# A change to a kernel

A Trainium2 kernel in raw Bass. Each change is traced through the code before it is run; then its result is given, and at the end why.

## The inputs

From the reference program:

~~~python
D_MODEL = 1024
BATCH = 1
SEQ = 512
DEPTH = 1
CHUNK = 64
Q_BLOCK = 128
ROPE_THETA = 10000.0
NORM_EPS = 1e-6
DA_HEADS = 4
DA_QK_DIM = 64
DA_V_DIM = 2 * DA_QK_DIM
DA_WIDTH = DA_HEADS * DA_V_DIM
HG_HEADS = 4
HG_DIM = 128
HG_WIDTH = HG_HEADS * HG_DIM
RW_HEADS = 8
RW_DIM = 64
RW_WIDTH = RW_HEADS * RW_DIM
RW_DECAY_LORA = 64
RW_A_LORA = 64
RW_V_LORA = 32
RW_GATE_LORA = 128
RW_GN_EPS = 64e-5
RW_COLS = (RW_WIDTH, RW_WIDTH, RW_WIDTH, RW_DECAY_LORA, RW_A_LORA, RW_GATE_LORA)
RW_SHIFT_WIDTH = sum(RW_COLS)
RW_SPLIT_IDX = tuple(np.cumsum(RW_COLS)[:-1].tolist())
N_BRANCHES = 3
FFN_HIDDEN = -(-8 * D_MODEL // (3 * 256)) * 256
ADA_WIDTH = 6 * D_MODEL
COL_SIZES = (
    2 * DA_HEADS * DA_QK_DIM, 2 * DA_HEADS * DA_QK_DIM, DA_WIDTH,
    HG_WIDTH, HG_WIDTH, HG_WIDTH, HG_WIDTH,
    RW_SHIFT_WIDTH,
    N_BRANCHES * D_MODEL,
)
IN_COLS = sum(COL_SIZES)
SPLIT_IDX = tuple(np.cumsum(COL_SIZES)[:-1].tolist())
~~~

The reference program's inputs, by name, type and shape:

~~~text
x: float32 [1, 512, 1024]
c: float32 [1, 1024]
positions: int32 [1, 512]
ada_w: float32 [1, 1024, 6144]
ada_b: float32 [1, 6144]
norm_mix_w: float32 [1, 1024]
norm_ffn_w: float32 [1, 1024]
w_in: float32 [1, 1024, 8448]
da_lambda: float32 [1, 4, 64]
da_subln_w: float32 [1, 128]
hg_lb: float32 [1, 512]
hg_norm_w: float32 [1, 128]
rw_mu: float32 [1, 1792]
rw_w0: float32 [1, 512]
rw_w2: float32 [1, 64, 512]
rw_a0: float32 [1, 512]
rw_a2: float32 [1, 64, 512]
rw_g2: float32 [1, 128, 512]
rw_k_k: float32 [1, 512]
rw_k_a: float32 [1, 512]
rw_r_k: float32 [1, 8, 64]
rw_gn_w: float32 [1, 512]
rw_gn_b: float32 [1, 512]
rw_v0: float32 [0, 512]
rw_v1: float32 [0, 512, 32]
rw_v2: float32 [0, 32, 512]
w_branch_a: float32 [1, 512, 1024]
w_branch_b: float32 [1, 512, 1024]
w_branch_c: float32 [1, 512, 1024]
w_out: float32 [1, 1024, 1024]
ffn_w_in: float32 [1, 1024, 5632]
ffn_w_out: float32 [1, 2816, 1024]
final_norm_w: float32 [1024]
~~~

## The kernel

This version passes the check below. Parts that the changes do not touch are left out, as marked.

~~~python
from contextlib import ExitStack
import concourse.bass as bass
from concourse import mybir
F32 = mybir.dt.float32
F32R = mybir.dt.float32r
U8 = mybir.dt.uint8
I32 = mybir.dt.int32
ALU = mybir.AluOpType
ACT = mybir.ActivationFunctionType
AX_X = mybir.AxisListType.X
P = 128
D = 1024
T = 512
KC = D // P
TB = T // P
# ... lines 16 to 23 left out
LEVELS = 7
RW_LEVELS = 6
PAIRS = T // P
DA_Q, DA_K, DA_V, HG_F, HG_I, HG_Q, HG_G, RW_U, GATES = 0, 512, 1024, 1536, 2048, 2560, 3072, 3584, 5376
# ... lines 28 to 30 left out
C_ID, C_PERM, C_ONES, C_BLK, C_MASK, C_MA, C_MB, C_ID64 = 0, 128, 256, 384, 512, 768, 896, 1024
C_FREQ, C_EPS, C_GEPS, C_HPI, C_SEL, C_SELT = 1088, 1089, 1090, 1091, 1092, 1124
NCONST = C_SELT + 512
EARLY = [
    [("rw lora", 2), ("rw kk", 2), ("rw kn", 4)] + [(("rw sums", n), 4) for n in range(3)]
    + [("rw pro", 2)] + [(("rw lev", i), 1) for i in range(1, RW_LEVELS - 1)]
# ... lines 37 to 49 stand in the diff
        end = total + sum(n for _, n in places)
        for name, n in places:
            if name == place:
                return number, total, end
            total += n
    raise KeyError(place)
def panels_before(part):
    parts = early_parts()
    return parts[part][0] if part < len(parts) else N_EARLY // 2
ADA = (0, 4, 1, 5, 2, 6, 3, 7) + tuple(range(12, 20)) + tuple(range(8, 12)) + tuple(range(20, 24))
RAW = 3
RING = 2
BANKS = 8
def panel_stream(w_in, ada_w, wbr, w_out, f_in, f_out):
    def stationary(w, col, kc=KC):
        return w.rearrange("(k p) n -> p k n", p=P)[:, 0:kc, col:col + 256]
    def moving(w, half, col):
        return w.rearrange("(k p) n -> p k n", p=P)[:, 4 * half:4 * half + 4, col:col + 512]
    out = [("ada", stationary(ada_w, 256 * n)) for n in ADA[:8]]
    late = [("ada", stationary(ada_w, 256 * n)) for n in ADA[8:]]
    for n in range(7):
# ... lines 71 to 84 stand in the diff
        out.append(("w", stationary(f_in, 256 * j)))
        if late:
            out.append(late.pop(0))
        out.append(("w", stationary(f_in, FFN + 256 * j)))
    fo = f_out.rearrange("(k p) n -> p k n", p=P)
    out += [("w", fo[:, 2 * j:2 * j + 2, :]) for j in range(FFN // 256)]
    assert not late
    return out
class Banks:
    def __init__(self):
        self.of, self.count, self.next, self.used = {}, [0] * BANKS, 0, BANKS
    def rotate(self, n):
        self.used, self.next = n, 0
    def add(self, *name, bank=None):
        if bank is None:
            bank = self.next
            self.next = (bank + 1) % self.used
        self.of[name] = (bank, self.count[bank])
        self.count[bank] += 1
def bank_plan():
    b = Banks()
    b.add("vectors")
    for q in range(4):
        b.add("ada", q)
        b.add("ada", 4 + q)
        b.add("h", 0, 2 * q)
# ... lines 111 to 121 stand in the diff
    for n in range(7):
        b.add("rw", 2 * n)
        b.add("rw", 2 * n + 1)
        late_ada()
# ... lines 126 to 135 left out
    def inverse_start(n):
        b.add("rw v", n)
        for ab in range(2):
            for g in range(2):
                b.add("rw sc", n, ab, g)
# ... lines 141 to 145 left out
    def level(n, i):
        if i < RW_LEVELS - 1:
            b.add("rw p", n, i)
        b.add("rw pt", n, i)
# ... lines 150 to 153 left out
    for c in range(PAIRS):
        last = c == PAIRS - 1
        b.add("rw kb", c, 0)
        b.add("rw o", c, bank=4 + c % 2)
# ... lines 158 to 186 left out
    for tb in range(TB):
        b.add("hg v", tb, bank=4 + tb)
    early(1)
    b.rotate(6)
    for lev in range(LEVELS + 1):
        for c in range(TB):
            b.add("hg sc", lev, c)
    for c in range(TB):
        b.add("hg tok", c)
# ... lines 196 to 198 left out
    for h in range(4):
        b.add("hg ss", h)
    b.rotate(8)
# ... lines 202 to 222 stand in the diff
            for m in range(2):
                b.add("branch", j, g, m)
    for n in range(2):
        for tb in range(TB):
# ... lines 227 to 229 left out
    for j in range(FFN // 256):
        for which in range(2):
            for m in range(2):
                b.add("ffn", j, which, m)
            if which == 0:
                late_ada()
    for tb in range(TB):
        for n in range(2):
            b.add("down", tb, n)
    assert not late
    return b
# ... lines 241 to 249 stand in the diff
    for j in range(FFN // 256):
        ends += [("bank", ("ffn", j, which, 1)) for which in range(2)]
    ends += [("down k", 2 * j + 2) for j in range(FFN // 256)]
    return ends
def build(nc, x, ada_w, w_in, wba, wbb, wbc, w_out, f_in, f_out, w2, a2, g2,
          vecs, consts, levels, gate_b, final_w, lam, positions, out):
    panels = panel_stream(w_in, ada_w, (wba, wbb, wbc), w_out, f_in, f_out)
    plan = bank_plan()
    with ExitStack() as ctx:
# ... lines 259 to 265 left out
        cst = sb("cst", [P, NCONST])
        lev_mask = sb("lev_mask", [P, 2 * LEVELS + 1, P], U8)
# ... lines 268 to 274 left out
        gate_row = sb("gate_row", [P, 2, D])
        ada_acc = sb("ada_acc", [P, 2, 2, 256])
        stage = gate_row[:, 1, :].rearrange("p (s t) -> p s t", s=2)
        early_out = nc.dram_tensor("early_out", (N_EARLY, P, T), F32, kind="Internal").ap()
# ... lines 279 to 287 left out
        x_in = at("x_in", 0, [P, TB, D])
        x_norm = at("x_norm", 16, [P, TB, D])
        h_tmp = at("h_tmp", 32, [P, 2, T])
        lev_f32 = at("lev_f32", 40, [P, 2 * LEVELS + 1, P])
# ... lines 292 to 314 left out
        UV = [[at(f"UV{p}{ab}", 24 + 4 * p + 2 * ab, [P, T]) for ab in range(2)] for p in range(2)]
        SC = [[at(f"SC{p}{ab}", 40 + 8 * p + 4 * ab, [P, 8, P]) for ab in range(2)] for p in range(2)]
# ... lines 317 to 336 left out
        qk = at("qk", 48, [P, 2, 4, T])
        v_tok = at("v_tok", 64, [P, TB, T])
        cos_sin = gate_row[:, 0, :].rearrange("p (s t) -> p s t", s=2)
        rot = at("rot", 76, [P, 4, T])
# ... lines 341 to 348 left out
        sg = [at("sg0", 0, [P, 3, 2, T]), at("sg1", 48, [P, 3, 2, T])]
# ... lines 350 to 363 left out
        bank_full = [ctx.enter_context(nc.semaphore(f"bank{b}_full")) for b in range(BANKS)]
        bank_free = [ctx.enter_context(nc.semaphore(f"bank{b}_free")) for b in range(BANKS)]
# ... lines 366 to 377 left out
        s_da_lo = sem("da_lo")
# ... lines 379 to 449 left out
        s_gates_in = [sem("gates_in0"), sem("gates_in1")]
# ... lines 451 to 465 left out
        def full(*use):
            bank, k = plan.of[use]
            return bank_full[bank], k + 1
        def free_sem(*use):
            return bank_free[plan.of[use][0]]
        def freed(*use):
            bank, k = plan.of[use]
            return bank_free[bank], k + 1
        weights = [n for n, (kind, _) in enumerate(panels) if kind == "w"]
        ends = panel_ends()
        assert len(ends) == len(weights)
        def slot_released(eng, m):
# ... lines 478 to 480 left out
            else:
                eng.wait_ge({"panel used": s_panel_used, "down k": s_down_k}[kind], what)
# ... lines 483 to 490 left out
        def split_by(place):
            number, part, end_ = stretch(place)
# ... lines 493 to 510 left out
        HALF = (slice(0, 64), slice(64, 128))
# ... lines 512 to 520 left out
        def _(sp):
            sp.dma_start(vrow[:, :], vecs).then_inc(s_vectors_in, 16)
            sp.dma_start(cst[:, :], consts).then_inc(s_constants_in, 16)
            for n, (kind, src) in enumerate(panels):
# ... lines 525 to 530 left out
        def _(pool):
# ... lines 532 to 535 left out
            def gate_bias(g):
                pool.dma_start(gate_row[:, g, :], gate_b[3 * D * g + 2 * D:3 * D * g + 3 * D].rearrange(
                    "(a n) -> a n", a=1).to_broadcast([P, D])).then_inc(s_gate_bias_in, 16)
# ... lines 539 to 544 left out
            for rows in HALF:
                nc.gpsimd.tensor_copy(lev64[rows, :, :], lev_f32[rows, 0:2 * RW_LEVELS, rows]).then_inc(s_masks, 1)
# ... lines 547 to 552 left out
            def reload(dst, u, n, arrived):
                pool.wait_ge(*spilled(u + n - 2))
                pool.wait_ge(*spilled(u + n - 1))
                pool.dma_start(dst, early_out[u:u + n].rearrange("u p t -> p u t")).then_inc(arrived, 16)
            for c in range(PAIRS):
                if c >= 2:
                    pool.wait_ge(*full("rw o", c - 2))
                for ab in range(2):
                    nc.gpsimd.memset(UV[c % 2][ab][HALF[1 - ab], :], 0.0).then_inc(s_rw_zero, 1)
                    pool.wait_ge(s_rw_zero, up(s_rw_zero))
            pool.wait_ge(*full("rw o", PAIRS - 1))
            reload(Z[:, :, :], E_Z, 4, s_z_in)
            reload(Hg[:, :, :], E_HG, 4, s_hg_in)
            pool.wait_ge(*freed("rw bv", 3))
            reload(Hq[:, :, :], E_HQ, 4, s_hq_in)
            pool.wait_ge(s_hg_k_left, 1)
            pool.wait_ge(*full("hg o", TB - 1))
# ... lines 570 to 583 stand in the diff
            pool.wait_ge(s_x1_ready, 2 * TB)
            pool.dma_start(final_row[:, :], final_w.rearrange("(a n) -> a n", a=1).to_broadcast([P, D])
# ... lines 586 to 591 left out
        def _(act):
            do = nc.scalar.activation
            split_next = [0]
            def split_hi():
                m = split_next[0]
                split_next[0] += 1
                if m >= len(weights):
                    return
                src = loaded(act, weights[m])
                if m >= RING:
                    slot_released(act, m - RING)
                do(whi[:, m % RING, 0:src.shape[1]], src, ACT.Copy).then_inc(s_panel_hi, 1)
                act.wait_ge(s_panel_hi, up(s_panel_hi))
            evicted = [0]
            def early(place):
                for part in early_parts()[:stretch(place)[1]]:
                    u = evicted[0]
                    if part[1] != u or not part[5]:
                        continue
                    evicted[0] += 1
                    act.wait_ge(*full("early", u))
                    if u >= 2:
                        act.wait_ge(*spilled(u - 2))
                    do(stage[:, u % 2, :], bank_of("early", u)[:, :], ACT.Copy).then_inc(free_sem("early", u), 1)
                    act.wait_ge(*freed("early", u))
                    act.dma_start(early_out[u], stage[:, u % 2, :]).then_inc(s_spilled[u % 2], 16)
                while split_next[0] < split_by(place):
                    split_hi()
            def norm(k, src, dst):
                for tb in range(TB):
# ... lines 622 to 627 left out
                    do(col(RSTD + tb), col(SS + tb), ACT.Sqrt, scale=1.0 / D, bias=cst[:, C_EPS:C_EPS + 1])\
# ... lines 629 to 695 left out
            def take_values(n):
                act.wait_ge(*full("rw v", n))
                ps = bank_of("rw v", n)
                do(UV[n % 2][0][HALF[0], :], ps[HALF[0], :], ACT.Copy).then_inc(s_rw_values, 1)
                act.wait_ge(s_rw_values, up(s_rw_values))
                do(UV[n % 2][1][HALF[1], :], ps[HALF[1], :], ACT.Copy).then_inc(free_sem("rw v", n), 1)
# ... lines 702 to 724 left out
            def take_u(c, ab):
                new = HALF[1 - ab]
# ... lines 727 to 737 left out
            for i in range(1, RW_LEVELS):
                take_t(0, i)
                if i < RW_LEVELS - 1:
                    early(("rw lev", i))
# ... lines 742 to 783 left out
            for c in range(4):
                act.wait_ge(*full("rw var", c))
                ps = bank_of("rw var", c)
                do(epi[:, c, :], ps[:, :], ACT.Ln, scale=1.0 / 64, bias=cst[:, C_GEPS:C_GEPS + 1])\
                    .then_inc(free_sem("rw var", c), 1)
                act.wait_ge(*freed("rw var", c))
# ... lines 790 to 799 stand in the diff
            act.wait_ge(s_hg_neg_abs, 1)
            do(q_lev[:, :, :], Hk[:, :, :], ACT.Exp).then_inc(s_act_step, 1)
# ... lines 802 to 807 left out
            split_hi()
# ... lines 809 to 821 left out
            for i in range(LEVELS):
# ... lines 823 to 827 left out
                early(("hg sc", i + 1))
            act.wait_ge(s_hg_lev, LEVELS)
            do(Z[:, :, :], Hb[:, :, :], ACT.Exp).then_inc(s_hg_e_b, 1)
            act.wait_ge(s_hg_e_b, up(s_hg_e_b))
            early("hg past")
            early("hg left")
# ... lines 834 to 836 left out
            for c in range(TB):
                early(("hg tok", c))
                act.wait_ge(*full("hg tok", c))
                ps = bank_of("hg tok", c)
                do(k_tok[:, :], ps[:, :], ACT.Copy).then_inc(free_sem("hg tok", c), 1)
                act.wait_ge(*freed("hg tok", c))
# ... lines 843 to 849 left out
            early("hg ss")
            for h in range(4):
                act.wait_ge(*full("hg ss", h))
                ps = bank_of("hg ss", h)
# ... lines 854 to 868 stand in the diff
                do(v_tok[:, tb, :], ps[:, :], ACT.Copy).then_inc(free_sem("da v", tb), 1)
                act.wait_ge(*freed("da v", tb))
# ... lines 871 to 878 stand in the diff
                        if t_ >= 3:
                            act.wait_ge(*full("da pt", t_ - 3))
# ... lines 881 to 884 left out
                if 1 <= t_ <= 4 * TB:
                    n = ((t_ - 1) % TB + 1) * P
                    act.wait_ge(*full("da pt", t_ - 1))
# ... lines 888 to 893 stand in the diff
                    act.wait_ge(*full("da o", h))
                    ps = bank_of("da o", h)
# ... lines 896 to 899 left out
                elif h >= 0 and t_ % 4 == 2:
                    act.wait_ge(*full("da ss", h))
                    ps = bank_of("da ss", h)
                    do(att2[:, :], ps[:, :], ACT.Ln, scale=1.0 / P, bias=cst[:, C_EPS:C_EPS + 1])\
                        .then_inc(free_sem("da ss", h), 1)
                    act.wait_ge(*freed("da ss", h))
                    do(att2[:, :], att2[:, :], ACT.Exp, scale=-0.5).then_inc(s_da_rstd, 1)
                    act.wait_ge(s_da_rstd, up(s_da_rstd))
                h = t_ // 4 - 2
                if h >= 0 and t_ % 4 == 0:
# ... lines 910 to 915 stand in the diff
                split_hi()
                act.wait_ge(s_gates_in[j % 2], 16 * (j // 2 + 1))
                do(sg[j % 2][:, :, :, :], sg[j % 2][:, :, :, :], ACT.Sigmoid).then_inc(s_gated, 1)
# ... lines 919 to 923 left out
            for n in range(4):
                split_hi()
            norm(1, x1, x1_norm)
            for j in range(FFN // 256):
                for which in range(2):
                    split_hi()
# ... lines 930 to 937 left out
            for j in range(FFN // 256):
# ... lines 939 to 944 left out
                split_hi()
            for tb in range(TB):
# ... lines 947 to 949 left out
                do(col(RSTD + tb), col(SS + tb), ACT.Sqrt, scale=1.0 / D, bias=cst[:, C_EPS:C_EPS + 1])\
                    .then_inc(s_rms, 1)
                act.wait_ge(s_rms, up(s_rms))
            assert split_next[0] >= len(weights), (split_next, len(weights))
        @block.vector
        def _(dve):
            v = nc.vector
            stream_next, split_next, taken = [0], [0], [0]
# ... lines 958 to 965 left out
            def ada_sum(n, i):
                src = loaded(dve, i).rearrange("p (k n) -> p k n", k=KC)
                if ADA.index(n) >= 2:
                    dve.wait_ge(*full("ada", ADA[ADA.index(n) - 2]))
                for k in range(KC):
# ... lines 971 to 974 left out
                    elif k < KC - 1:
# ... lines 976 to 982 left out
            def ada_out(n):
                dve.wait_ge(*full("ada", n))
                ps = bank_of("ada", n)
                section = n // 4
                if section in (2, 5):
                    dve.wait_ge(s_gate_bias_in, 16 * (1 + section // 3))
                    row = gate_row[:, section // 3, (n % 4) * 256:(n % 4) * 256 + 256]
                    tt(row, ps[:, 0:256], row, ALU.add).then_inc(free_sem("ada", n), 1)
                    dve.wait_ge(*freed("ada", n))
                else:
                    tt(ada_cols[:, 2 * n:2 * n + 2], ps[:, 0:2], vc[:, V_ADAB + 2 * n:V_ADAB + 2 * n + 2], ALU.add)\
                        .then_inc(free_sem("ada", n), 1)
                    dve.wait_ge(*freed("ada", n))
            def take_panel():
                m = split_next[0]
                split_next[0] += 1
                if m >= len(weights):
                    return
                i = weights[m]
                src = loaded(dve, i)
                dve.wait_ge(s_panel_hi, m + 1)
                n = src.shape[1]
                tt(wlo[:, m % RING, 0:n], src, whi[:, m % RING, 0:n].bitcast(F32), ALU.subtract)\
                    .then_inc(s_panel_taken, 1)
                dve.wait_ge(s_panel_taken, up(s_panel_taken))
                if i + 1 < len(panels) and panels[i + 1][0] == "ada":
                    late_sum(i + 1)
            def late_sum(i):
                ada_sum(ADA[8 + taken[0]], i)
                taken[0] += 1
            def early(place):
                while split_next[0] < split_by(place):
                    take_panel()
# ... lines 1016 to 1077 left out
                        .then_inc(free_sem("rw", b), 1)
# ... lines 1079 to 1149 left out
            def angles(x_):
                dst = ang[:, x_, :]
                if x_:
# ... lines 1153 to 1155 left out
                    ts(ang[:, 2, :], ang[:, 2, :], cst[:, C_FREQ:C_FREQ + 1], ALU.mult).then_inc(s_dve_step, 1)
# ... lines 1157 to 1176 left out
            def begin_inverse(n):
# ... lines 1178 to 1181 left out
                for ab in range(2):
                    for g in range(2):
                        dve.wait_ge(*full("rw sc", n, ab, g))
                        ps = bank_of("rw sc", n, ab, g)
                        mask = cst[:, C_MASK + P * ab:C_MASK + P * ab + P]
                        tt(SC[n % 2][ab][:, 4 * g:4 * g + 4, :], four(ps[:, :]), bcast(mask.unsqueeze(1), P, 4, P), ALU.mult)\
                            .then_inc(free_sem("rw sc", n, ab, g), 1)
                        dve.wait_ge(*freed("rw sc", n, ab, g))
# ... lines 1190 to 1197 left out
            def level(n, i):
# ... lines 1199 to 1203 left out
                dve.wait_ge(*full("rw pt", n, i))
                v.copy_predicated(XT[n % 2][:, :, :], lmask(i, 1), by_chunk(bank_of("rw pt", n, i)[:, :]))\
                    .then_inc(free_sem("rw pt", n, i), 1)
                dve.wait_ge(*freed("rw pt", n, i))
# ... lines 1208 to 1217 left out
            for i in range(1, RW_LEVELS):
                level(0, i)
                if i < RW_LEVELS - 1:
                    early(("rw lev", i))
            for c in range(PAIRS - 1):
                if c == 0:
                    angles(1)
                elif c == 1:
# ... lines 1226 to 1270 left out
            for c in range(4):
                ts(o_rows(c), o_rows(c), vc[:, V_GNW + c:V_GNW + c + 1], ALU.mult, vc[:, V_GNB + c:V_GNB + c + 1], ALU.add)\
# ... lines 1273 to 1278 stand in the diff
                dve.wait_ge(*full("rw g", c))
                ps = bank_of("rw g", c)
                tt(by_chunk(epi2[:, c, :]), o_rows(c), by_chunk(ps[:, :]), ALU.mult).then_inc(free_sem("rw g", c), 1)
                dve.wait_ge(*freed("rw g", c))
# ... lines 1283 to 1289 stand in the diff
            stt(Hk[:, :, :], Z[:, :, :], -1.0, Z[:, :, :], ALU.mult, ALU.min).then_inc(s_hg_neg_abs, 1)
            dve.wait_ge(s_hg_neg_abs, up(s_hg_neg_abs))
# ... lines 1292 to 1296 left out
            take_panel()
# ... lines 1298 to 1320 left out
            def gather(lev, mask):
                for c in range(TB):
                    dve.wait_ge(*full("hg sc", lev, c))
                    ps = bank_of("hg sc", lev, c)
                    v.copy_predicated(ST[:, c, :, :], bcast(mask.unsqueeze(1), P, 4, P), four(ps[:, :]))\
                        .then_inc(free_sem("hg sc", lev, c), 1)
                    dve.wait_ge(*freed("hg sc", lev, c))
            for i in range(LEVELS):
# ... lines 1329 to 1332 left out
                if i == 0:
                    dve.wait_ge(s_hg_key, 1)
                    gather(0, lev_mask[:, 2 * LEVELS, :])
# ... lines 1336 to 1344 left out
                early(("hg sc", i + 1))
            gather(LEVELS, lev_mask[:, 2 * LEVELS - 1, :])
# ... lines 1347 to 1352 left out
            early("hg past")
            early("hg left")
# ... lines 1355 to 1358 left out
            for c in range(TB - 1):
                early(("hg tok", c))
# ... lines 1361 to 1371 left out
                    v.tensor_copy(Hs[:, 0, 0:2], Hs[:, 0, 0:2]).then_inc(free_sem("hg s", c), 1)
                    dve.wait_ge(*freed("hg s", c))
# ... lines 1374 to 1379 stand in the diff
                tt(q_lev[:, h, :], q_lev[:, h, :], Z[:, h, :], ALU.mult).then_inc(s_dve_step, 1)
                dve.wait_ge(s_dve_step, up(s_dve_step))
# ... lines 1382 to 1384 left out
            for h in range(4):
                dve.wait_ge(s_hg_hi, h + 1)
# ... lines 1387 to 1393 stand in the diff
                ps = bank_of("da rot", n)
                x_ = qk[:, n // 4, n % 4, :]
                tt(rot[:, n % 4, :], ps[:, :], cos_sin[:, 1, :], ALU.mult).then_inc(free_sem("da rot", n), 1)
                dve.wait_ge(*freed("da rot", n))
                tt(x_, x_, cos_sin[:, 0, :], ALU.mult).then_inc(s_dve_step, 1)
                dve.wait_ge(s_dve_step, up(s_dve_step))
                tt(x_, x_, rot[:, n % 4, :], ALU.add).then_inc(s_roped, 1)
                dve.wait_ge(s_roped, up(s_roped))
            ada_out(19)
            for t_ in range(4 * TB + 5):
                if t_ % 4 == 0 and 4 <= t_ <= 4 * TB:
                    ada_out(7 + t_ // 4)
                if 1 <= t_ <= 4 * TB:
                    n, r = ((t_ - 1) % TB + 1) * P, (t_ - 1) % 3
                    dve.wait_ge(*freed("da s", t_ - 1, 0))
                    dve.wait_ge(*freed("da s", t_ - 1, 1))
                    v.reciprocal(col(RS, 2), col(SUM + 2 * r, 2)).then_inc(s_dve_step, 1)
# ... lines 1411 to 1418 left out
                if t_ < 4 * TB:
                    n, nb = (t_ % TB + 1) * P, NB + 2 * (t_ % 3)
                    for m in range(2):
                        dve.wait_ge(*full("da s", t_, m))
                        v.reduce_max(col(MX + m), bank_of("da s", t_, m)[:, 0:n], AX_X).then_inc(s_dve_step, 1)
# ... lines 1424 to 1433 stand in the diff
                    stt(att[:, :], att[:, :], col(SUBW), att2[:, :], ALU.mult, ALU.mult).then_inc(s_da_out, 1)
                    dve.wait_ge(s_da_out, up(s_da_out))
                h = t_ // 4 - 2
                if h >= 0 and t_ % 4 == 0:
# ... lines 1438 to 1443 stand in the diff
                gates, other = sg[j % 2], br[j]
                dve.wait_ge(s_gated, j + 1)
                dve.wait_ge(s_branch_in[j], 16)
                tt(other[:, :, :], gates[:, 2, :, :], other[:, :, :], ALU.mult).then_inc(s_dve_step, 1)
                dve.wait_ge(s_dve_step, up(s_dve_step))
                for m in range(2):
                    dve.wait_ge(*full("branch", j, 0, m))
                    tt(mg[:, m, :], gates[:, 0, m, :], bank_of("branch", j, 0, m)[:, :], ALU.mult)\
# ... lines 1452 to 1455 left out
                for m in range(2):
                    dve.wait_ge(*full("branch", j, 1, m))
                    tt(gates[:, 1, m, :], gates[:, 1, m, :], bank_of("branch", j, 1, m)[:, :], ALU.mult)\
                        .then_inc(free_sem("branch", j, 1, m), 1)
                    dve.wait_ge(*freed("branch", j, 1, m))
                    tt(mg[:, m, :], mg[:, m, :], gates[:, 1, m, :], ALU.add).then_inc(s_mg_sum, 1)
# ... lines 1462 to 1467 left out
            for n in range(3):
                take_panel()
            dve.wait_ge(s_x_again, 16)
            for n in range(2):
                if n:
                    take_panel()
                for tb in range(TB):
                    dve.wait_ge(*full("out", n, tb))
                    ps = bank_of("out", n, tb)
                    cols_ = slice(n * T, n * T + T)
# ... lines 1478 to 1487 left out
            for j in range(FFN // 256):
                take_panel()
                take_panel()
# ... lines 1491 to 1499 left out
                if j < 4:
                    ada_out(20 + j)
            for j in range(FFN // 256):
# ... lines 1503 to 1508 left out
                take_panel()
            dve.wait_ge(s_final_weight_in, 16)
            for tb in range(TB):
                for n in range(2):
                    dve.wait_ge(*full("down", tb, n))
                    ps = bank_of("down", tb, n)
                    cols_ = slice(n * T, n * T + T)
# ... lines 1516 to 1524 left out
        def _(pe):
# ... lines 1526 to 1529 left out
            ada_at = [i for i, (kind, _) in enumerate(panels) if kind == "ada"]
            def begin(*use):
                bank, k = plan.of[use]
                assert k == started[bank], use
                started[bank] += 1
                if k:
                    pe.wait_ge(bank_free[bank], k)
                return psum[bank]
            def end(instruction, *use):
                instruction.then_inc(bank_full[plan.of[use][0]], 1)
            def mm(out_, lhsT, rhs, start=True, stop=True):
                return t.matmul(out_, lhsT, rhs, start=start, stop=stop, skip_group_check=True)
            def next_panel():
                m = m_next[0]
                m_next[0] += 1
                pe.wait_ge(s_panel_taken, weights[m] + 1)
                return m % RING
            def split3(ps, w, x_, first, last):
                mm(ps, w[0], x_[0], first, False)
                mm(ps, w[0], x_[1], False, False)
                return mm(ps, w[1], x_[0], False, last)
            def stationary_unit(slot, m, xs, kcs, *use, h_from=None):
                ps = begin(*use)
                for k in range(kcs):
                    if h_from is not None:
                        pe.wait_ge(s_h_lo, h_from + k + 1)
                    at_ = slice(256 * k + P * m, 256 * k + P * m + P)
# ... lines 1557 to 1563 stand in the diff
                    for tb, ps in enumerate(tiles):
                        for k in range(4):
                            kk, cols_ = 4 * half + k, slice(T * k, T * k + T)
                            toks = slice(tb * P, tb * P + P)
                            last = split3(ps[:, :], (xs[0][:, kk, toks], xs[1][:, kk, toks]),
# ... lines 1569 to 1574 stand in the diff
                            between()
            def ada(n):
                pe.wait_ge(s_panel_taken, ada_at[ADA.index(n)] + 1)
                ps = begin("ada", n)
                acc = ada_acc[:, ada_slot(n), :, :]
                if n // 4 in (2, 5):
                    for x_ in range(2):
                        last = mm(ps[:, 0:256], ones, acc[:, x_, :], x_ == 0, x_ == 1)
                else:
                    for m in range(2):
                        for x_ in range(2):
                            last = mm(ps[:, m:m + 1], acc[:, x_, P * m:P * m + P], ones[:, 0:1], x_ == 0, x_ == 1)
                end(last, "ada", n)
            def late_ada():
                ada(ADA[late_next[0]])
                late_next[0] += 1
            def transposes(k, src, kcs):
                pe.wait_ge(s_normed, TB * (k + 1))
                for kc in kcs:
                    ps = begin("h", k, kc)
# ... lines 1595 to 1598 left out
            def early(place):
                inputs = {"h": (hhi, hlo), "rw": (oc_hi, oc_lo)}
                number, at, _ = stretch(place)
                for part in range(at, at + dict(EARLY[number])[place]):
                    panel, u, k0, source, begins, ends_ = early_parts()[part]
                    if part == 0 or panels_before(part - 1) != panel:
                        early_slot[0] = next_panel()
                    if u == E_RW:
                        pe.wait_ge(s_rw_split, 1)
                    ps, slot = begin("early", u) if begins else bank_of("early", u), early_slot[0]
                    for k in range(k0, k0 + 4):
                        at_ = slice(256 * k + P * (u % 2), 256 * k + P * (u % 2) + P)
                        last = split3(ps[:, :], (whi[:, slot, at_], wlo[:, slot, at_]),
                                      (inputs[source][0][:, k, :], inputs[source][1][:, k, :]),
                                      begins and k == k0, ends_ and k == k0 + 3)
                    if ends_:
                        end(last, "early", u)
            h_in = (hhi, hlo)
            pe.wait_ge(s_vectors_in, 16)
            pe.wait_ge(s_constants_in, 16)
            ps = begin("vectors")
            end(t.transpose(ps[:, 0:NVEC], vrow[:, :], cst[0:NVEC, C_ID:C_ID + NVEC]), "vectors")
# ... lines 1621 to 1624 left out
            for n in range(7):
                slot = next_panel()
                for m in range(2):
                    stationary_unit(slot, m, h_in, KC, "rw", 2 * n + m, h_from=None if n or m else 0)
                late_ada()
# ... lines 1630 to 1632 left out
            for c in range(4):
                ps = begin("rw w", c)
                end(mm(ps[:, :], lora_w[0:64, 0, c * P:c * P + P], lora_in[0:64, :]), "rw w", c)
                ps = begin("rw a", c)
                end(mm(ps[:, :], lora_w[64:128, 0, c * P:c * P + P], lora_in[64:128, :]), "rw a", c)
# ... lines 1638 to 1689 left out
            def level_p(n, i):
                pe.wait_ge(*freed("rw t", n, i))
                if i > 1:
                    pe.wait_ge(*freed("rw pt", n, i - 1))
# ... lines 1694 to 1712 left out
            def read_state(c, ab):
                new, uv, sc = HALF[1 - ab], UV[c % 2][ab], SC[c % 2][ab]
                for g in range(2):
                    pe.wait_ge(*freed("rw sc", c, ab, g))
# ... lines 1717 to 1744 left out
            def new_values(c, ab):
                new = HALF[1 - ab]
                pe.wait_ge(*freed("rw pt", c, RW_LEVELS - 1))
# ... lines 1748 to 1816 left out
            for c in range(4):
                ps = begin("rw mean", c)
                end(mm(by_chunk(ps[:, :]), pair_ones, o_rows(c)), "rw mean", c)
            for c in range(4):
                ps = begin("rw bv", c)
                end(mm(ps[:, :], cst[0:8, C_SELT + P * c:C_SELT + P * c + P], bonus[:, :]), "rw bv", c)
            early("rw var")
            pe.wait_ge(s_rw_sq, 1)
            for c in range(4):
                ps = begin("rw var", c)
                end(mm(ps[:, :], pair_ones, epi[:, c, :]), "rw var", c)
            pe.wait_ge(s_rw_lora, 2)
            for c in range(4):
                ps = begin("rw g", c)
                end(mm(ps[:, :], lora_w[:, 1, c * P:c * P + P], gate_lo[:, :]), "rw g", c)
            early("rw g")
            early("rw past")
            moving_units(h_in, [("hg v", tb) for tb in range(TB)])
# ... lines 1835 to 1837 left out
            for lev in range(LEVELS + 1):
                if lev:
                    early(("hg sc", lev))
                    pe.wait_ge(s_hg_lev, lev)
                else:
                    pe.wait_ge(s_hq_in, 16)
                q, k_ = (q_lev, k_lev) if lev else (Hq, Hk)
                for c in range(TB):
                    ps = begin("hg sc", lev, c)
                    for h in range(4):
                        last = mm(ps[:, h * P:h * P + P], k_[:, h, c * P:c * P + P], q[:, h, c * P:c * P + P])
                    end(last, "hg sc", lev, c)
            early("hg past")
            early("hg left")
            pe.wait_ge(s_hg_k_left, 1)
            for c in range(TB):
                early(("hg tok", c))
                ps = begin("hg tok", c)
                for h in range(4):
                    last = t.transpose(ps[:, h * P:h * P + P], Hk[:, h, c * P:c * P + P], ident)
                end(last, "hg tok", c)
                if c:
                    pe.wait_ge(*freed("hg s", c - 1))
                ps = begin("hg o", c)
                for h in range(4):
                    o, v_ = ps[:, h * P:h * P + P], Hv[:, c, h * P:h * P + P]
                    last = mm(o, v_, ST[:, c, h, :], True, c == 0)
                    if c:
                        last = mm(o, Hs[:, h, :], Hq[:, h, c * P:c * P + P], False, True)
                end(last, "hg o", c)
                if c < TB - 1:
                    pe.wait_ge(*freed("hg tok", c))
                    ps = begin("hg s", c)
                    for h in range(4):
                        last = mm(ps[:, h * P:h * P + P], k_tok[:, h * P:h * P + P], Hv[:, c, h * P:h * P + P])
                    end(last, "hg s", c)
            early("hg ss")
            pe.wait_ge(s_hg_sq, 1)
            for h in range(4):
                ps = begin("hg ss", h)
                end(mm(ps[:, :], ones, k_lev[:, h, :]), "hg ss", h)
            def rotated(ns):
                for n in ns:
# ... lines 1881 to 1888 stand in the diff
                pe.wait_ge(*freed("da v", tb))
# ... lines 1890 to 1900 stand in the diff
            for t_ in range(4 * TB + 3):
                if t_ >= 6 and t_ % 4 == 2:
                    pe.wait_ge(s_da_sq, (t_ - 6) // 4 + 1)
                    ps = begin("da ss", (t_ - 6) // 4)
                    end(mm(ps[:, :], ones, att2[:, :]), "da ss", (t_ - 6) // 4)
                if t_ + 2 < 4 * TB:
# ... lines 1907 to 1912 stand in the diff
                    if i == 0:
                        po = begin("da o", h)
                    for j in range(i + 1):
                        last = mm(po[:, i * P:i * P + P], v_tok[:, j, h * P:h * P + P],
# ... lines 1917 to 1919 left out
                if t_ < 4 * TB:
                    pe.wait_ge(s_da_p, t_ + 1)
                    ps = begin("da pt", t_)
                    for j in range(t_ % TB + 1):
                        last = t.transpose(ps[:, j * P:j * P + P], prob[:, t_ % 3, 0, j * P:j * P + P], ident)
                    end(last, "da pt", t_)
            pe.wait_ge(s_da_lo, 4)
            for j in range(4):
                for g, source in enumerate(((oa_hi, oa_lo), (ob_hi, ob_lo))):
# ... lines 1929 to 1932 left out
            for n in range(2):
                moving_units((mg_hi, mg_lo), [("out", n, tb) for tb in range(TB)])
            transposes(1, x1_norm, range(KC))
            for j in range(FFN // 256):
                for which in range(2):
                    slot = next_panel()
                    for m in range(2):
                        stationary_unit(slot, m, h_in, KC, "ffn", j, which, m, h_from=None if j or which or m else KC)
                    if which == 0 and j < 4:
                        late_ada()
            tiles = [[begin("down", tb, n) for n in range(2)] for tb in range(TB)]
            def down(slot, kk, tb, n):
                toks, col0 = slice(tb * P, tb * P + P), D * (kk % 2) + T * n
# ... lines 1946 to 1962 left out
def constants():
# ... lines 1964 to 1990 left out
    lev = np.zeros((P, 2 * LEVELS + 1, P), np.float32)
# ... lines 1992 to 1998 left out
def kernel(**inputs):
# ... lines 2000 to 2017 left out
    aps = [nc.dram_tensor(f"in_{k}", v.shape, mybir.dt.from_np(v.dtype), kind="ExternalInput").ap()
           for k, v in arrays.items()]
    aps.append(nc.dram_tensor("out_x", (T, D), F32, kind="ExternalOutput").ap())
# ... lines 2021 to 2023 left out
~~~

## The check

Each version is built for the chip and then run in the instruction-level simulator with its race detector on. The run must end, and the outputs must be finite and agree with the reference within bounds. A version can fail by a data race, a semaphore race, a deadlock, NaN or inf, wrong values, a read of memory that it has not written, or a refusal by the build. The simulator fills memory that was never written with NaN and refuses most reads of bytes that still belong to an earlier tile.

## Change 1, to the kernel above

~~~diff
--- before.py
+++ after.py
@@ -37,13 +37,22 @@
     + [((what, c), 1) for c in range(PAIRS - 1) for what in ("rw lo", "rw mid", "rw hi")]
     + [(("rw fin", k), 1) for k in range(5)]
     + [("rw mean", 2), ("rw var", 2), ("rw g", 4), ("rw past", 4), ("rw end", 0)],
-    [(("hg z", 0), 6), (("hg z", 1), 6)] + [(("hg sc", lev), 3) for lev in range(1, LEVELS + 1)]
-    + [("hg past", 3), ("hg left", 2)] + [(("hg tok", c), 1) for c in range(TB)] + [("hg ss", 2), ("hg end", 0)],
+    [(("hg z", 0), 2), (("hg z", 1), 2)] + [(("hg sc", lev), 1) for lev in range(1, LEVELS + 1)]
+    + [("hg past", 2), ("hg left", 1)] + [(("hg tok", c), 1) for c in range(TB)] + [("hg ss", 2), ("hg end", 0)],
+    [(("da", t), 2 if t % 8 in (2, 5) else 1) for t in range(4 * TB)] + [(("da", 4 * TB + 1), 2), (("da", 4 * TB + 2), 2)]
+    + [("da end", 0)],
 ]
-E_Z, E_HQ, E_HG, E_QK, E_GATES, E_RW, N_EARLY = 0, 4, 8, 12, 20, 44, 52
+E_Z, E_HQ, E_HG, E_QK, E_RW, N_EARLY = 0, 4, 8, 12, 32, 52
+def e_gates(j):
+    return 20 + 6 * j + (8 if j >= 2 else 0)
 def early_parts():
-    parts = [(u // 2, u, 4 * half, "h", half == 0, half == 1) for u in range(E_RW) for half in range(2)]
-    return parts + [(u // 2, u, 0, "rw", True, True) for u in range(E_RW, N_EARLY)]
+    parts = []
+    for u in range(N_EARLY):
+        if E_RW <= u < E_RW + 8:
+            parts.append((u // 2, u, 0, "rw", True, True))
+        else:
+            parts += [(u // 2, u, 4 * half, "h", half == 0, half == 1) for half in range(2)]
+    return parts
 def stretch(place):
     total = 0
     for number, places in enumerate(EARLY):
@@ -57,6 +66,7 @@
     parts = early_parts()
     return parts[part][0] if part < len(parts) else N_EARLY // 2
 ADA = (0, 4, 1, 5, 2, 6, 3, 7) + tuple(range(12, 20)) + tuple(range(8, 12)) + tuple(range(20, 24))
+LATE_AT = (2, 5, 8, 11)
 RAW = 3
 RING = 2
 BANKS = 8
@@ -71,14 +81,18 @@
         out += [("w", stationary(w_in, RW_U + 256 * n)), late.pop(0)]
     early = [("w", stationary(w_in, base + 256 * n)) for base in (HG_F, HG_Q, HG_G) for n in range(2)]
     early += [("w", stationary(w_in, DA_Q + 256 * n)) for n in range(4)]
-    early += [("w", stationary(w_in, GATES + D * g + 256 * j)) for j in range(4) for g in range(3)]
-    early += [("w", stationary(wbr[2], 256 * j, 4)) for j in range(4)]
-    at_hg = panels_before(stretch("rw end")[1])
+    gates = [("w", stationary(w_in, GATES + D * g + 256 * j)) for j in range(4) for g in range(3)]
+    early += gates[:6] + [("w", stationary(wbr[2], 256 * j, 4)) for j in range(4)] + gates[6:]
+    at_hg, at_da = (panels_before(stretch(place)[1]) for place in ("rw end", "hg end"))
     out += early[:at_hg]
     out += [("w", moving(w_in, half, HG_I)) for half in range(2)]
-    out += early[at_hg:]
+    out += early[at_hg:at_da]
     out += [("w", moving(w_in, half, DA_V)) for half in range(2)]
-    out += [late.pop(0) for _ in range(5)]
+    out.append(late.pop(0))
+    for n, panel in enumerate(early[at_da:]):
+        out.append(panel)
+        if n < 4:
+            out.append(late.pop(0))
     out += [("w", stationary(w, 256 * j, 4)) for j in range(4) for w in wbr[:2]]
     out += [("w", moving(w_out, half, 512 * n)) for n in range(2) for half in range(2)]
     for j in range(FFN // 256):
@@ -111,11 +125,11 @@
         b.add("h", 0, 2 * q + 1)
     late = list(ADA[8:])
     parts = early_parts()
-    stretch_end = [0] + [stretch(place)[1] for place in ("rw end", "hg end")]
+    stretch_end = [0] + [stretch(place)[1] for place in ("rw end", "hg end", "da end")]
     def early(number):
         for part in parts[stretch_end[number]:stretch_end[number + 1]]:
             if part[4]:
-                b.add("early", part[1], bank=6 + part[1] % 2)
+                b.add("early", part[1], bank=7 if number == 2 else 6 + part[1] % 2)
     def late_ada(bank=None):
         if late:
             b.add("ada", late.pop(0), bank=bank)
@@ -202,21 +216,22 @@
     for tb in range(TB):
         b.add("da v", tb)
     for n in range(8):
-        b.add("da rot", n)
-    late_ada()
+        b.add("da rot", n, bank=4 + n % 4)
+    late_ada(bank=0)
+    early(2)
     b.rotate(4)
     for t in range(-2, 4 * TB + 3):
         if t >= 6 and t % 4 == 2:
-            b.add("da ss", (t - 6) // 4, bank=5)
+            b.add("da ss", (t - 6) // 4, bank=4)
         if t + 2 < 4 * TB:
             for m in range(2):
                 b.add("da s", t + 2, m)
-        if t in range(3, 4 * TB, 4):
-            late_ada(bank=5)
+        if t in LATE_AT:
+            late_ada(bank=4)
         if 0 <= t < 4 * TB:
             b.add("da pt", t, bank=4)
     for h in range(4):
-        b.add("da o", h, bank=6 + h % 2)
+        b.add("da o", h, bank=5 + h % 2)
     b.rotate(8)
     for j in range(4):
         for g in range(2):
@@ -241,9 +256,10 @@
 def panel_ends():
     ends = [("bank", ("rw", 2 * n + 1)) for n in range(7)]
     early = [("bank", ("early", 2 * q + 1)) for q in range(N_EARLY // 2)]
-    at_hg = panels_before(stretch("rw end")[1])
+    at_hg, at_da = (panels_before(stretch(place)[1]) for place in ("rw end", "hg end"))
     ends += early[:at_hg] + [("panel used", 1), ("bank", ("hg v", TB - 1))]
-    ends += early[at_hg:] + [("panel used", 2), ("bank", ("da v", TB - 1))]
+    ends += early[at_hg:at_da] + [("panel used", 2), ("bank", ("da v", TB - 1))]
+    ends += early[at_da:]
     ends += [("bank", ("branch", j, g, 1)) for j in range(4) for g in range(2)]
     for n in range(2):
         ends += [("panel used", 3 + n), ("bank", ("out", n, TB - 1))]
@@ -570,14 +586,14 @@
             reload(qk[:, :, :, :].rearrange("p a h t -> p (a h) t"), E_QK, 8, s_qk_in)
             pool.wait_ge(s_roped, 8)
             gate_bias(0)
-            pool.wait_ge(*full("early", N_EARLY - 1))
+            pool.wait_ge(*full("early", E_RW + 7))
             for j in range(4):
                 if j == 1:
-                    pool.wait_ge(s_da_lo, 4)
+                    pool.wait_ge(*full("da pt", 4 * TB - 1))
                 elif j >= 2:
                     pool.wait_ge(s_mg_sum, 2 * j - 2)
                 reload(br[j][:, :, :], E_RW + 2 * j, 2, s_branch_in[j])
-                reload(sg[j % 2][:, :, :, :].rearrange("p g m t -> p (g m) t"), E_GATES + 6 * j, 6, s_gates_in[j % 2])
+                reload(sg[j % 2][:, :, :, :].rearrange("p g m t -> p (g m) t"), e_gates(j), 6, s_gates_in[j % 2])
             gate_bias(1)
             pool.wait_ge(s_mg_sum, 8)
             pool.dma_start(x1[:, :, :], x.rearrange("(b p) d -> p b d", p=P)).then_inc(s_x_again, 16)
@@ -790,10 +806,10 @@
             do(epi[:, :, :], epi[:, :, :], ACT.Exp, scale=-0.5).then_inc(s_rw_rstd, 1)
             act.wait_ge(s_rw_rstd, up(s_rw_rstd))
             early("rw g")
+            early("rw past")
             act.wait_ge(*freed("rw g", 3))
             do(oc_hi[:, :, :], epi2[:, :, :], ACT.Copy).then_inc(s_rw_hi, 1)
             act.wait_ge(s_rw_hi, up(s_rw_hi))
-            early("rw past")
             early("rw end")
             act.wait_ge(s_rw_split, 1)
             split_hi()
@@ -854,15 +870,15 @@
                 do(Z[:, h, :], ps[:, :], ACT.Ln, scale=1.0 / P, bias=cst[:, C_EPS:C_EPS + 1])\
                     .then_inc(free_sem("hg ss", h), 1)
                 act.wait_ge(*freed("hg ss", h))
+            early("hg end")
             do(Z[:, :, :], Z[:, :, :], ACT.Exp, scale=-0.5).then_inc(s_hg_rstd, 1)
             act.wait_ge(s_hg_rstd, up(s_hg_rstd))
+            split_hi()
             act.wait_ge(s_hg_out, 4)
             for h in range(4):
                 do(ob_hi[:, h, :], q_lev[:, h, :], ACT.Copy).then_inc(s_hg_hi, 1)
                 act.wait_ge(s_hg_hi, up(s_hg_hi))
-            early("hg end")
             act.wait_ge(s_hg_split, 4)
-            split_hi()
             for tb in range(TB):
                 act.wait_ge(*full("da v", tb))
                 ps = bank_of("da v", tb)
@@ -871,8 +887,6 @@
             for t_ in range(4 * TB + 5):
                 n = (t_ % TB + 1) * P
                 h = t_ // 4 - 1
-                if t_ == 4 * TB:
-                    split_hi()
                 if t_ < 4 * TB:
                     for m in range(2):
                         act.wait_ge(s_max, 2 * t_ + m + 1)
@@ -888,6 +902,8 @@
                     ps = bank_of("da pt", t_ - 1)
                     do(probT[(t_ - 1) % 2][:, 0:n], ps[:, 0:n], ACT.Copy).then_inc(free_sem("da pt", t_ - 1), 1)
                     act.wait_ge(*freed("da pt", t_ - 1))
+                if ("da", t_) in dict(EARLY[2]):
+                    early(("da", t_))
                 if h >= 0 and t_ % 4 == 1:
                     if h:
                         act.wait_ge(s_da_lo, h)
@@ -910,6 +926,7 @@
                     act.wait_ge(s_da_out, h + 1)
                     do(oa_hi[:, h, :], att[:, :], ACT.Copy).then_inc(s_da_hi, 1)
                     act.wait_ge(s_da_hi, up(s_da_hi))
+            early("da end")
             act.wait_ge(s_da_lo, 4)
             for j in range(4):
                 split_hi()
@@ -1273,6 +1290,7 @@
                     .then_inc(s_dve_step, 1)
                 dve.wait_ge(s_dve_step, up(s_dve_step))
             early("rw g")
+            early("rw past")
             tt(O, O, chunks(epi2), ALU.add).then_inc(s_dve_step, 1)
             dve.wait_ge(s_dve_step, up(s_dve_step))
             for c in range(4):
@@ -1283,7 +1301,6 @@
             dve.wait_ge(s_rw_hi, 1)
             tt(oc_lo[:, :, :], epi2[:, :, :], oc_hi[:, :, :].bitcast(F32), ALU.subtract).then_inc(s_rw_split, 1)
             dve.wait_ge(s_rw_split, up(s_rw_split))
-            early("rw past")
             early("rw end")
             take_panel()
             dve.wait_ge(s_z_in, 16)
@@ -1374,6 +1391,7 @@
             early(("hg tok", TB - 1))
             early("hg ss")
             early("hg end")
+            take_panel()
             dve.wait_ge(s_hg_rstd, 1)
             dve.wait_ge(s_hg_silu, 1)
             for h in range(4):
@@ -1387,7 +1405,6 @@
                 tt(ob_lo[:, h, :], q_lev[:, h, :], ob_hi[:, h, :].bitcast(F32), ALU.subtract)\
                     .then_inc(s_hg_split, 1)
                 dve.wait_ge(s_hg_split, up(s_hg_split))
-            take_panel()
             dve.wait_ge(s_cos_sin, 1)
             for n in range(8):
                 dve.wait_ge(*full("da rot", n))
@@ -1401,8 +1418,8 @@
                 dve.wait_ge(s_roped, up(s_roped))
             ada_out(19)
             for t_ in range(4 * TB + 5):
-                if t_ % 4 == 0 and 4 <= t_ <= 4 * TB:
-                    ada_out(7 + t_ // 4)
+                if t_ - 1 in LATE_AT:
+                    ada_out(8 + LATE_AT.index(t_ - 1))
                 if 1 <= t_ <= 4 * TB:
                     n, r = ((t_ - 1) % TB + 1) * P, (t_ - 1) % 3
                     dve.wait_ge(*freed("da s", t_ - 1, 0))
@@ -1424,10 +1441,8 @@
                         dve.wait_ge(s_dve_step, up(s_dve_step))
                         ts(col(nb + m), col(MX + m), -0.125, ALU.mult).then_inc(s_max, 1)
                         dve.wait_ge(s_max, up(s_max))
-                if t_ in range(2, 4 * TB, 4):
-                    late_sum(weights[split_next[0]] - 4 + t_ // 4)
-                elif t_ == 4 * TB - 1:
-                    take_panel()
+                if ("da", t_) in dict(EARLY[2]):
+                    early(("da", t_))
                 h = t_ // 4 - 1
                 if h >= 0 and t_ % 4 == 3:
                     dve.wait_ge(s_da_rstd, h + 1)
@@ -1438,6 +1453,7 @@
                     dve.wait_ge(s_da_hi, h + 1)
                     tt(oa_lo[:, h, :], att[:, :], oa_hi[:, h, :].bitcast(F32), ALU.subtract).then_inc(s_da_lo, 1)
                     dve.wait_ge(s_da_lo, up(s_da_lo))
+            early("da end")
             for j in range(4):
                 take_panel()
                 take_panel()
@@ -1557,7 +1573,7 @@
                     last = split3(ps[:, :], (whi[:, slot, at_], wlo[:, slot, at_]),
                                   (xs[0][:, k, :], xs[1][:, k, :]), k == 0, k == kcs - 1)
                 end(last, *use)
-            def moving_units(xs, uses, between=None):
+            def moving_units(xs, uses, between=None, past_block=None):
                 tiles = [begin(*u) for u in uses]
                 for half in range(2):
                     slot = next_panel()
@@ -1569,6 +1585,8 @@
                                           (whi[:, slot, cols_], wlo[:, slot, cols_]), kk == 0, kk == KC - 1)
                         if half:
                             end(last, *uses[tb])
+                            if past_block:
+                                past_block(tb)
                     if not half:
                         last.then_inc(s_panel_used, 1)
                         if between:
@@ -1881,8 +1899,8 @@
                     pe.wait_ge(s_qk_in, 16)
                     ps = begin("da rot", n)
                     end(mm(ps[:, :], cst[:, C_PERM:C_PERM + P], qk[:, n // 4, n % 4, :]), "da rot", n)
-            moving_units(h_in, [("da v", tb) for tb in range(TB)], between=lambda: rotated(range(4)))
-            rotated(range(4, 8))
+            moving_units(h_in, [("da v", tb) for tb in range(TB)], between=lambda: rotated(range(4)),
+                         past_block=lambda tb: rotated([4 + tb]))
             late_ada()
             pe.wait_ge(s_roped, 8)
             for tb in range(TB):
@@ -1890,11 +1908,11 @@
             def scores(t_):
                 h, i = divmod(t_, TB)
                 n = (i + 1) * P
-                for m in range(2):
-                    rows = slice(64 * m, 64 * m + 64)
-                    ps = begin("da s", t_, m)
-                    mm(ps[:, 0:n], qk[rows, 0, h, i * P:i * P + P], qk[rows, 1, h, 0:n], True, False)
-                    end(mm(ps[:, n - P:n], cst[rows, C_MA:C_MA + P], cst[rows, C_MB:C_MB + P], False, True),
+                ps = [begin("da s", t_, m) for m in range(2)]
+                for m, rows in enumerate(HALF):
+                    mm(ps[m][:, 0:n], qk[rows, 0, h, i * P:i * P + P], qk[rows, 1, h, 0:n], True, False)
+                for m, rows in enumerate(HALF):
+                    end(mm(ps[m][:, n - P:n], cst[rows, C_MA:C_MA + P], cst[rows, C_MB:C_MB + P], False, True),
                         "da s", t_, m)
             scores(0)
             scores(1)
@@ -1905,8 +1923,10 @@
                     end(mm(ps[:, :], ones, att2[:, :]), "da ss", (t_ - 6) // 4)
                 if t_ + 2 < 4 * TB:
                     scores(t_ + 2)
-                if t_ in range(3, 4 * TB, 4):
+                if t_ in LATE_AT:
                     late_ada()
+                if ("da", t_) in dict(EARLY[2]):
+                    early(("da", t_))
                 if 1 <= t_ <= 4 * TB:
                     h, i = divmod(t_ - 1, TB)
                     pe.wait_ge(*freed("da pt", t_ - 1))
~~~

### Trace

1. The hunks in order.
- EARLY: stretch 1 shrinks and a third stretch of `("da", t)` places is added. `E_RW` becomes 32, `e_gates(j)` is new, and `early_parts` is rebuilt.
- `LATE_AT` is new. `panel_stream` and `panel_ends` move gate panels past DA_V and interleave late ada panels.
- `bank_plan`: da rot on 4..7, ada 19 on 0, early stretch 2 on 7, da ss/ada/pt on 4, da o on 5/6.
- Pool: waits for early 39, then for `da pt` 15 before j = 1, and reloads from `e_gates(j)`.
- Act and DVE: "rw past", "hg end" and the DA_V split move earlier, and `("da", t)` calls and "da end" are added.
- PE: `past_block`, reordered `scores`, `LATE_AT`, early work in attention.

2. Part counts. Stretch 0 is 2+2+4+12+2+4+9+5+2+2+4+4 = 52. Stretch 1 is 4+7+2+1+4+2 = 20, ending at 72. Stretch 2 is 16 + 4 extras (t = 2, 5, 10, 13) + 4 = 24, ending at 96. `early_parts` gives 44·2 + 8 = 96. Part 52 is unit 26, so at_hg = 13. Units 26..31 take parts 52..63 and units 32..39 take 64..71. Part 72 is unit 40, so at_da = 20. All boundaries are whole panels.

3. Do units still name the right columns? Early panels are 6 HG, 4 QK, gates j = 0,1 (units 20..31), wbr[2] (32..39), gates j = 2,3 (40..51). `e_gates` returns 20, 26, 40, 46. They agree. `panel_ends` inserts the moving pair at the same at_da, and the ada panels are not weights.

4. Ada order. The stream after DA_V is ada19, e20, ada8, e21, ada9, e22, ada10, e23, ada11, e24, e25. `take_panel` sums the one ada panel that follows each weight, so no explicit `late_sum` is missing. The late list gives 7 + 5 + 4 = 16. The sum for ada10 waits for ada8 full (PE t_=2) and ada11's for ada9 (t_=5). e22 is first used at PE t_=6 and e23 at t_=10, and PE consumes ada10 and ada11 at 8 and 11. No cycle arises here.

5. Does a single bank 7 starve the early units? Unit 40 is parts 72, 73 (da0, da1). Unit 41 is da2 and needs 40 freed. Act at `("da", 2)` evicts units with parts before 74, which is 40. That call follows Act's exps of t_=2 and the copy of `da pt` 1, neither needing PE's early at 2. Middle: unit 44 at da6, 7; unit 45 starts at da8, where Act evicts 44. Unit 46 is da10 and 47 starts at da11. Last: 49 is da14, 15; 50 at da17 needs 49, evicted at Act 17; 51 at da18 needs 50, evicted at Act 18; "da end" evicts 51. PE t_=18 issues da ss 3 before early, so Act 18's later wait on it is also met. Every begin finds its eviction.

6. Stretch 1, two banks. Unit 31 ends at "hg past" (part 63), unit 32 begins there and needs 30, evicted by sc 7. Unit 33 at "hg left" needs 31, and Act's "hg left" evicts parts below 65. Units 34..37 follow one per tok place, and 38, 39 at "hg ss" need 36, 37, evicted at Act's tok 3 and "hg ss". This closes.

7. Bank 4 order. The plan per t is ss, ada, pt; PE begins ss, scores, `late_ada`, early, da o, pt. At t=2, ada8 waits for pt 1 freed (Act iteration 2). pt 2 waits for ada8 freed, by `ada_out(8)` at the head of DVE iteration 3, before the normalisation that pt 2 needs anyway. At t=6, ss 0 waits for pt 5 freed, copied by Act before its ss wait. At t=11, ada11 follows pt 10, and DVE iteration 12 frees it. The `assert k == started[bank]` holds.

8. Other banks. Bank 7: early 39, rot 3, rot 7, early 40. Bank 6: early 38, rot 2, rot 6, da o 1, 3. Bank 5: rot 1, 5, da o 0, 2. Bank 0: da v 0, ada 19, scores. `past_block` begins rot 4+tb after da v tb ends. Its first wait is for DVE to free rot 0..3, issued between the halves. The second half needs DA_V panel 1, which DVE now takes before its hg_rstd wait. Act splits it after the rstd Exp, which needs only hg ss. No wait returns to PE's da v.

9. `scores`. Both banks are begun first, then row tiles 0..63 and 64..127 alternate. Could two row tiles collide in one bank? The PSUM page of the Trainium skill calls that an error in one bank × quadrant. Here rotate(4) gives m = 0 and 1 different banks, and each bank keeps its start, then its accumulate. No fault.

10. Moved "rw past". Act's call waits for units 22, 23, issued by PE's early("rw g") after the rw g matmuls. Their banks need units 20, 21 evicted, which Act's early("rw var") and early("rw g") do. PE's "rw past" does not wait for DVE to free rw g. DVE's oc_lo still follows oc_hi. No cycle.

11. Staging. `stage` is gate_row row 1 and cos_sin is row 0, so spills in attention do not touch row 0. `gate_bias(1)` follows the reload of units 46..51, whose `spilled(50)` and `spilled(51)` waits mean every spill has left stage. Each parity's next spill waits for the previous one, so the counts are not mixed.

12. Pool's earlier j = 1 load. sg1 occupies 48..60 KiB, inside qk at 48..64. The last qk reader is scores(15), at PE t_=13. `full("da pt", 15)` comes from PE t_=15, and the TensorE page states that matmuls complete in program order. So sg1 is ordered. br[1]'s address is in left-out lines; if it lay on att, v_tok or probT it would race with the last head. A 4 KiB tile fits at 60..64 beside sg1, but that is not printed. br[0] and sg0 are gated by s_roped 8 and the last part of stretch 1, as early in the run as before.

13. Hidden dependencies. The body of `split_by` and the placement of hhi/hlo are left out. Stretch 2 reads hhi/hlo until PE t_=18. `split_by` takes its number from `stretch`, and if it scales with that number, the `("da", t)` calls replace the removed take and split. Both engines use the same function, so their counts stay equal.

14. Weighing. No printed line gives a deadlock, a bank mismatch or wrong indices. The riskiest new access is the sg1/br[1] reload, with sg1 over qk, closed for sg1 by `pool.wait_ge(*full("da pt", 4 * TB - 1))`. The remaining doubt is in the left-out addresses and `split_by`. The forecast is a pass.

Verdict before the run: it passes the check (chance of passing: 80 in 100).

### Result

The version passed the check. It also gave the right result on a Trainium2 chip.

## Why change 1 passed

A near version deadlocked:

~~~text
DeadlockException: Deadlock detected!
simulate(): machine quiescent with 42 timeline(s) still parked — deadlock:
  core 0 I-1380: parked on SemWait { wait: SyncWait { sync_type: semaphore, id: 104, ant_name: Some("bank4_full"), wait_mode: sem_ge_imm, wait_value: Some(27), wait_reg: None }, receive_overhead_ns: 8 }
  core 0 I-247: parked on SemWait { wait: SyncWait { sync_type: semaphore, id: 173, ant_name: Some("panel_taken"), wait_mode: sem_ge_imm, wait_value: Some(52), wait_reg: None }, receive_overhead_ns: 0 }
[cut]
~~~

From that version to this one:

~~~diff
--- before.py
+++ after.py
@@ -40,5 +40,5 @@
     [(("hg z", 0), 2), (("hg z", 1), 2)] + [(("hg sc", lev), 1) for lev in range(1, LEVELS + 1)]
     + [("hg past", 2), ("hg left", 1)] + [(("hg tok", c), 1) for c in range(TB)] + [("hg ss", 2), ("hg end", 0)],
-    [(("da", t), 2 if t % 4 == 3 else 1) for t in range(4 * TB)] + [(("da", 4 * TB + 1), 2), (("da", 4 * TB + 2), 2)]
+    [(("da", t), 2 if t % 8 in (2, 5) else 1) for t in range(4 * TB)] + [(("da", 4 * TB + 1), 2), (("da", 4 * TB + 2), 2)]
     + [("da end", 0)],
 ]
@@ -67,4 +67,5 @@
     return parts[part][0] if part < len(parts) else N_EARLY // 2
 ADA = (0, 4, 1, 5, 2, 6, 3, 7) + tuple(range(12, 20)) + tuple(range(8, 12)) + tuple(range(20, 24))
+LATE_AT = (2, 5, 8, 11)
 RAW = 3
 RING = 2
@@ -226,5 +227,5 @@
             for m in range(2):
                 b.add("da s", t + 2, m)
-        if t in range(3, 4 * TB, 4):
+        if t in LATE_AT:
             late_ada(bank=4)
         if 0 <= t < 4 * TB:
@@ -1418,6 +1419,6 @@
             ada_out(19)
             for t_ in range(4 * TB + 5):
-                if t_ % 4 == 0 and 4 <= t_ <= 4 * TB:
-                    ada_out(7 + t_ // 4)
+                if t_ - 1 in LATE_AT:
+                    ada_out(8 + LATE_AT.index(t_ - 1))
                 if 1 <= t_ <= 4 * TB:
                     n, r = ((t_ - 1) % TB + 1) * P, (t_ - 1) % 3
@@ -1923,5 +1924,5 @@
                 if t_ + 2 < 4 * TB:
                     scores(t_ + 2)
-                if t_ in range(3, 4 * TB, 4):
+                if t_ in LATE_AT:
                     late_ada()
                 if ("da", t_) in dict(EARLY[2]):
~~~

The riskiest place is the single bank 7 for the attention stretch. `begin("early", u)` waits until Act has evicted the previous unit. Act's `early(place)` evicts only parts in `early_parts()[:stretch(place)[1]]`, those before the place begins. From places 0 to 15, Act reaches the next place only after `act.wait_ge(*full("da pt", t_ - 1))`, and PE issues that transpose after its own early work. So none of these places may end one unit and begin the next.

With `2 if t % 8 in (2, 5) else 1`, the double places hold parts 74-75, 78-79, 84-85 and 88-89: units 41, 43, 46 and 48, each whole.

The near version's `2 if t % 4 == 3 else 1` gives place 3 parts 75 and 76. PE finishes unit 41, then begins 42 and waits for 41 to be freed. Act frees it at place 4, after waiting for `da pt` 3, which PE has not issued. The `bank4_full` wait of 27 is likely that one; the full count is not printed. Place 11 (parts 85-86) straddles too. `panel_taken` 52 is panel index 51, the first gate panel after ada 9, so its waiter is likely a consequence. The listing is cut before any `bank7_free` wait. The rule comes from the code.

The trace in hindsight. The forecast was right. Step 5 decided it: it sampled the units on bank 7 and concluded that every begin finds its eviction. The conclusion is true, but the step skipped units 42, 43 and 48, and the begin of 42 is where the near version locks. It also did not state that a double place up to place 15 must not straddle two units. Steps 4 and 7 cover the other moved item, `LATE_AT`. Steps 12 and 13 rested on left-out lines: the address of `br[1]`, the place of hhi/hlo and the body of `split_by`. The pass in the simulator with its race detector settles the first two for this build, and the correct result on the chip agrees; the shared split count is settled by the run ending.

To carry over. When work in chunks is spread over a loop and its accumulators share one PSUM bank, check that no slot of the schedule both ends one accumulator and begins the next if the evicting engine first waits for something the producer issues later in the same trip.
